# Turned V tiles: meta-token blocks of all eight heads gathered in one SBUF buffer and stored to the V scratch together after the last tile

A Trainium2 kernel in raw Bass, reviewed for correctness before it was run.

## The reference

~~~python
import math
import jax, jax.numpy as jnp
from jax import lax
import numpy as np
D_MODEL = 1024
BATCH = 1
SEQ = 1024
DEPTH = 1
N_META = 16
CHUNK = 64
GDN_HEADS = 8
GDN_DK = 128
GDN_DV = 128
GDN_CONV = 4
RET_HEADS = 4
RET_DK = 256
RET_DV = 256
D_FF = 2816
FFN_CONV = 3
ROPE_BASE = 10000.0
EPS = 1e-6
GDN_QK = GDN_HEADS * GDN_DK
GDN_V = GDN_HEADS * GDN_DV
RET_QK = RET_HEADS * RET_DK
RET_V = RET_HEADS * RET_DV
IN_WIDTHS = (GDN_QK, GDN_QK, GDN_V, GDN_V, GDN_HEADS, GDN_HEADS,
             RET_QK, RET_QK, RET_V, RET_V, D_MODEL, D_MODEL)
D_IN = sum(IN_WIDTHS)
SPLIT_IDX = tuple(int(i) for i in np.cumsum(IN_WIDTHS)[:-1])
kernel_name = 'hybrid_gdn_retention_convffn_meta'
def rmsnorm(x, g):
    xf = x.astype(jnp.float32)
    y = xf * lax.rsqrt(jnp.mean(xf * xf, axis=-1, keepdims=True) + EPS)
    return (y * g.astype(jnp.float32)).astype(x.dtype)
def causal_dwconv(x, w):
    K, C = w.shape
    return lax.conv_general_dilated(
        x, w[:, None, :].astype(x.dtype), window_strides=(1,), padding=[(K - 1, 0)],
        dimension_numbers=('NWC', 'WIO', 'NWC'), feature_group_count=C)
def l2norm(x):
    return x * lax.rsqrt(jnp.sum(x * x, axis=-1, keepdims=True) + EPS)
def rotary(x, pos):
    half = x.shape[-1] // 2
    inv = 1.0 / (ROPE_BASE ** (jnp.arange(half, dtype=jnp.float32) / half))
    ang = pos[:, None] * inv[None, :]
    cos = jnp.cos(ang)[None, :, None, :]
    sin = jnp.sin(ang)[None, :, None, :]
    x1, x2 = x[..., :half], x[..., half:]
    return jnp.concatenate([x1 * cos - x2 * sin, x2 * cos + x1 * sin], axis=-1)
def to_chunks(t, pad):
    widths = [(0, 0), (pad, 0)] + [(0, 0)] * (t.ndim - 2)
    t = jnp.pad(t, widths)
    B, Lp = t.shape[0], t.shape[1]
    t = t.reshape((B, Lp // CHUNK, CHUNK) + t.shape[2:])
    perm = (0, 3, 1, 2) + tuple(range(4, t.ndim))
    return t.transpose(perm)
def from_chunks(o, pad):
    N, B, H, C, d = o.shape
    o = o.transpose(1, 0, 3, 2, 4).reshape(B, N * C, H, d)
    return o[:, pad:]
def gated_delta_chunked(q, k, v, log_g, beta):
    L = q.shape[1]
    pad = (-L) % CHUNK
    dk = q.shape[-1]
    q = to_chunks(q * (dk ** -0.5), pad)
    k = to_chunks(k, pad)
    v = to_chunks(v, pad)
    beta = to_chunks(beta, pad)
    G = jnp.cumsum(to_chunks(log_g, pad), axis=-1)
    tril = jnp.asarray(np.tril(np.ones((CHUNK, CHUNK), dtype=bool)))
    strict = jnp.asarray(np.tril(np.ones((CHUNK, CHUNK), dtype=bool), -1))
    diff = G[..., :, None] - G[..., None, :]
    decay = jnp.where(tril, jnp.exp(jnp.where(tril, diff, 0.0)), 0.0)
    kb = k * beta[..., None]
    M = jnp.where(strict, jnp.einsum('bhncd,bhnsd->bhncs', kb, k) * decay, 0.0)
    eye = jnp.eye(CHUNK, dtype=M.dtype)
    T = lax.linalg.triangular_solve(eye + M, jnp.broadcast_to(eye, M.shape),
                                    left_side=True, lower=True, unit_diagonal=True)
    u = jnp.einsum('bhncs,bhnsd->bhncd', T, v * beta[..., None])
    w = jnp.einsum('bhncs,bhnsd->bhncd', T, kb * jnp.exp(G)[..., None])
    attn = jnp.einsum('bhncd,bhnsd->bhncs', q, k) * decay
    q_dec = q * jnp.exp(G)[..., None]
    G_last = G[..., -1]
    k_dec = k * jnp.exp(G_last[..., None] - G)[..., None]
    g_last = jnp.exp(G_last)
    def step(S, xs):
        u_c, w_c, a_c, qd_c, kd_c, gl_c = xs
        v_new = u_c - jnp.einsum('bhcd,bhde->bhce', w_c, S)
        o_c = jnp.einsum('bhcd,bhde->bhce', qd_c, S) + jnp.einsum('bhcs,bhse->bhce', a_c, v_new)
        S = S * gl_c[..., None, None] + jnp.einsum('bhcd,bhce->bhde', kd_c, v_new)
        return S, o_c
    xs = tuple(jnp.moveaxis(t, 2, 0) for t in (u, w, attn, q_dec, k_dec, g_last))
    B, H = q.shape[0], q.shape[1]
    S0 = jnp.zeros((B, H, dk, v.shape[-1]), jnp.float32)
    _, o = lax.scan(step, S0, xs)
    return from_chunks(o, pad)
def retention_chunked(q, k, v):
    H = q.shape[2]
    dk = q.shape[-1]
    lg = jnp.log(1.0 - 2.0 ** (-5.0 - jnp.arange(H, dtype=jnp.float32)))
    L = q.shape[1]
    pad = (-L) % CHUNK
    q = to_chunks(q, pad)
    k = to_chunks(k * (dk ** -0.5), pad)
    v = to_chunks(v, pad)
    idx = jnp.arange(CHUNK, dtype=jnp.float32)
    tril = jnp.asarray(np.tril(np.ones((CHUNK, CHUNK), dtype=bool)))
    dmask = jnp.where(tril, jnp.exp((idx[:, None] - idx[None, :]) * lg[:, None, None]), 0.0)
    inner = jnp.einsum('bhncs,bhnse->bhnce',
                       jnp.einsum('bhncd,bhnsd->bhncs', q, k) * dmask[None, :, None], v)
    q_dec = q * jnp.exp((idx[None, :] + 1.0) * lg[:, None])[None, :, None, :, None]
    k_dec = k * jnp.exp((CHUNK - 1.0 - idx[None, :]) * lg[:, None])[None, :, None, :, None]
    g_chunk = jnp.exp(CHUNK * lg)[None, :, None, None]
    def step(S, xs):
        in_c, qd_c, kd_c, v_c = xs
        o_c = in_c + jnp.einsum('bhcd,bhde->bhce', qd_c, S)
        S = S * g_chunk + jnp.einsum('bhcd,bhce->bhde', kd_c, v_c)
        return S, o_c
    xs = tuple(jnp.moveaxis(t, 2, 0) for t in (inner, q_dec, k_dec, v))
    S0 = jnp.zeros((q.shape[0], H, dk, v.shape[-1]), jnp.float32)
    _, o = lax.scan(step, S0, xs)
    return from_chunks(o, pad)
def mixer_block(hn, pos, w_in, conv_w, a_log, dt_bias, gdn_norm, w_out):
    B, L, _ = hn.shape
    f32 = jnp.float32
    proj = hn @ w_in.astype(hn.dtype)
    gq, gk, gv, gz, ga, gb, rq, rk, rv, rg, gate_a, gate_b = jnp.split(proj, SPLIT_IDX, axis=-1)
    qkv = jax.nn.silu(causal_dwconv(jnp.concatenate([gq, gk, gv], axis=-1), conv_w))
    gq, gk, gv = jnp.split(qkv.astype(f32), (GDN_QK, 2 * GDN_QK), axis=-1)
    gq = l2norm(gq.reshape(B, L, GDN_HEADS, GDN_DK))
    gk = l2norm(gk.reshape(B, L, GDN_HEADS, GDN_DK))
    gv = gv.reshape(B, L, GDN_HEADS, GDN_DV)
    beta = jax.nn.sigmoid(gb.astype(f32))
    log_g = -jnp.exp(a_log.astype(f32)) * jax.nn.softplus(ga.astype(f32) + dt_bias.astype(f32))
    o_a = gated_delta_chunked(gq, gk, gv, log_g, beta)
    o_a = o_a * lax.rsqrt(jnp.mean(o_a * o_a, axis=-1, keepdims=True) + EPS) * gdn_norm.astype(f32)
    y_a = (o_a * jax.nn.silu(gz.astype(f32).reshape(B, L, GDN_HEADS, GDN_DV))).reshape(B, L, GDN_V)
    rq = rotary(rq.astype(f32).reshape(B, L, RET_HEADS, RET_DK), pos)
    rk = rotary(rk.astype(f32).reshape(B, L, RET_HEADS, RET_DK), pos)
    o_b = retention_chunked(rq, rk, rv.astype(f32).reshape(B, L, RET_HEADS, RET_DV))
    o_b = o_b * lax.rsqrt(jnp.mean(o_b * o_b, axis=-1, keepdims=True) + EPS)
    y_b = jax.nn.silu(rg.astype(f32)) * o_b.reshape(B, L, RET_V)
    y = jax.nn.sigmoid(gate_a.astype(f32)) * y_a + jax.nn.sigmoid(gate_b.astype(f32)) * y_b
    return y.astype(hn.dtype) @ w_out.astype(hn.dtype)
def conv_ffn(hn, w_up, conv_w, conv_b, w_down):
    u = causal_dwconv(hn @ w_up.astype(hn.dtype), conv_w) + conv_b.astype(hn.dtype)
    a, b = jnp.split(u, 2, axis=-1)
    return (jax.nn.silu(a) * b) @ w_down.astype(hn.dtype)
def setup_inputs(seed: int = 0) -> dict:
    key = jax.random.key(seed)
    ks = jax.random.split(key, 16)
    f32 = jnp.float32
    nrm = lambda k, shape, s: jax.random.normal(k, shape, f32) * s
    dt = jnp.exp(jax.random.uniform(ks[6], (DEPTH, GDN_HEADS), f32, math.log(1e-3), math.log(1e-1)))
    return {
        'x': nrm(ks[0], (BATCH, SEQ, D_MODEL), 1.0),
        'meta': nrm(ks[1], (N_META, D_MODEL), 1.0),
        'norm1': 1.0 + nrm(ks[2], (DEPTH, D_MODEL), 0.02),
        'w_in': nrm(ks[3], (DEPTH, D_MODEL, D_IN), D_MODEL ** -0.5),
        'gdn_conv_w': nrm(ks[4], (DEPTH, GDN_CONV, 2 * GDN_QK + GDN_V), GDN_CONV ** -0.5),
        'gdn_a_log': jnp.log(jax.random.uniform(ks[5], (DEPTH, GDN_HEADS), f32, 1.0, 16.0)),
        'gdn_dt_bias': dt + jnp.log(-jnp.expm1(-dt)),
        'gdn_norm': 1.0 + nrm(ks[7], (DEPTH, GDN_DV), 0.02),
        'w_out': nrm(ks[8], (DEPTH, D_MODEL, D_MODEL), D_MODEL ** -0.5),
        'norm2': 1.0 + nrm(ks[9], (DEPTH, D_MODEL), 0.02),
        'w_ffn_up': nrm(ks[10], (DEPTH, D_MODEL, 2 * D_FF), D_MODEL ** -0.5),
        'ffn_conv_w': nrm(ks[11], (DEPTH, FFN_CONV, 2 * D_FF), FFN_CONV ** -0.5),
        'ffn_conv_b': nrm(ks[12], (DEPTH, 2 * D_FF), 0.02),
        'w_ffn_down': nrm(ks[13], (DEPTH, D_FF, D_MODEL), D_FF ** -0.5),
        'norm_f': 1.0 + nrm(ks[14], (D_MODEL,), 0.02),
    }
def reference(x, meta, norm1, w_in, gdn_conv_w, gdn_a_log, gdn_dt_bias, gdn_norm, w_out,
              norm2, w_ffn_up, ffn_conv_w, ffn_conv_b, w_ffn_down, norm_f):
    B = x.shape[0]
    h = jnp.concatenate(
        [jnp.broadcast_to(meta.astype(x.dtype)[None], (B, N_META, D_MODEL)), x], axis=1)
    pos = jnp.arange(h.shape[1], dtype=jnp.float32)
    for layer in range(DEPTH):
        h = h + mixer_block(rmsnorm(h, norm1[layer]), pos, w_in[layer], gdn_conv_w[layer],
                            gdn_a_log[layer], gdn_dt_bias[layer], gdn_norm[layer], w_out[layer])
        h = h + conv_ffn(rmsnorm(h, norm2[layer]), w_ffn_up[layer], ffn_conv_w[layer],
                         ffn_conv_b[layer], w_ffn_down[layer])
    h = rmsnorm(h, norm_f)
    return h[:, N_META:]
_drawn_inputs = setup_inputs
def setup_inputs(seed=0):
    import zlib
    import numpy as np
    out = dict(_drawn_inputs(seed))
    spreads = {}
    factors = {'norm1': 3.116, 'gdn_norm': 8.0, 'norm2': 10.973, 'ffn_conv_b': 22.117, 'norm_f': 23.601}
    for name, (base, spread) in spreads.items():
        noise = np.random.default_rng([zlib.crc32(name.encode()), seed]).standard_normal(out[name].shape)
        drawn = base * np.exp(spread * noise) if base else spread * noise
        out[name] = __import__('jax').numpy.asarray(drawn.astype(out[name].dtype))
    for name, factor in factors.items():
        out[name] = (out[name] * factor).astype(out[name].dtype)
    return out
~~~

## The kernel before

This version passed the check below.

Parts that the change does not touch are left out, as marked.

~~~python
import math
from contextlib import ExitStack
import numpy as np
import concourse.bass as bass
from concourse import mybir
F32 = mybir.dt.float32
F32R = mybir.dt.float32r
ACT = mybir.ActivationFunctionType
ALU = mybir.AluOpType
AX = mybir.AxisListType
SB_BASE, SB_BYTES = 16512, 212832
P = 128
D = 1024
KC = D // P
SEQ = 1024
META = 16
CH = 128
NCH = 9
FRONT = 4
T = FRONT + META + SEQ
TW = NCH * CH
PAD = TW - META - SEQ
LEAD = TW - T
N3 = T // 3
GH = 8
RH = 4
HALF = 128
D_FF = 2816
FT = D_FF // P
GCONV = 4
FCONV = 3
EPS = 1e-6
SLOTS = 2
C_COL = FRONT + META - (FCONV - 1)
C_W = T - C_COL
C_N = C_W // 3
H2 = 516
HP = H2 // 2
XPAD = 2 * H2 - C_W
J0 = 3
NPAIR = FT - J0
KH = FT // 2
NDOWN = 7 * KH
DW, DA, DIN, DEARLY = 8, 8, 3, 3
TAIL = 4
# ... lines 46 to 49 left out
T_ROT, T_K, T_RV, T_Q, T_V, T_ZB, T_ZA, T_END = 0, 16, 24, 32, 40, 48, 64, 80
T_UP = T_END + KC
T_ALL = T_UP + 2 * FT
IN_STARTS = ([c + P * n for c in (RQ0, RK0) for n in range(8)]
# ... lines 54 to 56 left out
PAR_GCONV = 0
PAR_N1 = PAR_GCONV + GCONV * 24
PAR_N2 = PAR_N1 + KC
PAR_GN = PAR_N2 + KC
PAR_FCONV = PAR_GN + 1
PAR_FB = PAR_FCONV + FCONV * 2 * FT
PAR_NF = PAR_FB + 2 * FT
PAR_W = PAR_NF + KC
PAR_A = PAR_FCONV
C_ID = 0
C_ONES = C_ID + P
C_EPS = C_ONES + P
C_EPSQ = C_EPS + 1
C_HEAD = C_EPSQ + 1
C_TRIU = C_HEAD
C_UPTO = C_TRIU + P
C_BELOW = C_UPTO + P
C_L5 = C_BELOW + P
C_RDEC = C_L5 + 64
C_RROW = C_RDEC + RH * CH
C_RCOL = C_RROW + RH * CH
C_BLK = C_RCOL + RH
C_W_ALL = C_BLK + 4
RV_STEPS = ([(0, 512, (c,)) for c in range(9)]
            + [(512, 256, c) for c in ((0,), (1,), (2, 3), (4, 5), (6,), (7,), (8,))]
            + [(768, 256, c) for c in ((0,), (1,), (2,), (3, 4), (5,), (6,), (7,), (8,))])
RV_A, RV_B, RV_C = 3 * T_RV, 3 * T_RV + 9, 3 * T_RV + 16
S_RQ, S_RV, S_K, S_Q, S_V = 0, 16, 24, 32, 40
S_N = 48
BATCH = 4
NBATCH = 3
B32 = 32
INV_STEPS = 2 + 2 * (B32 - 1)
Q_EPS = EPS * P * P
def shape_constants():
# ... lines 92 to 114 left out
    rope = np.zeros((P, 2, T))
    rope[:, :, FRONT:] = np.stack([np.cos(ang), np.sin(ang)], 1)
    return c.astype(np.float32), rope.astype(np.float32)
def project_block(pe, psum, bank, wh, wl, xh, xl, k, col, n):
# ... lines 119 to 331 left out
def third_columns(t, j):
# ... lines 333 to 336 left out
    if T_K <= t:
        return (FRONT, FRONT + 348, FRONT + 694)[j], (348, 346, 346)[j]
    return N3 * j, N3
def stores_before(t):
# ... lines 341 to 343 left out
def program(nc, io, sc, out):
    with ExitStack() as ctx:
# ... lines 346 to 352 left out
        def sem(name):
            return ctx.enter_context(nc.semaphore("f1_" + name))
        psum = ctx.enter_context(nc.psum_tensor("a_psum", [P, 8, 512], F32))
        arena = ctx.enter_context(nc.sbuf_tensor("arena", [P, SB_BYTES // 4], F32))
# ... lines 357 to 360 left out
        wh, wl = ([x[:, s, :, :] for s in range(SLOTS)] for x in (wh2, wl2))
        post = [sb(f"post{s}", [P, T]) for s in range(5)]
        par = sb("a_par", [P, PAR_A])
        y = sb("y", [P, KC, T])
# ... lines 365 to 370 left out
        gtmp = sb("gates_work", [P, NCH, 2 * GH])
        gabs = sb("gates_abs", [P, NCH, GH])
        gcum = sb("gates_cum", [P, NCH * GH])
        ext = sb("ext", [P, 10 * 1024 + 512])
        post += [sb(f"post{s}", [P, T]) for s in (5, 6)]
        o_hi, o_lo = sb("o_hi", [P, GH, P], F32R), sb("o_lo", [P, GH, P], F32R)
        row_bytes = 4 * T
# ... lines 378 to 424 left out
        ts_two = sb("act_sum2", [P, 512], over=set_at[0] + 30 * D)
        raw, acc, st = post[0:2], post[2], post[3:5]
        spare = post[5:7]
        LOG_G, BETA, NBEG, EGL, KDEC, MB, NK = (slice(n * GH, n * GH + GH) for n in range(7))
        def tile8(flat):
# ... lines 430 to 432 left out
        def erow(at, n=1024):
            return tile8(ext[:, at:at + n])
        def brow(n):
            return tile8(post[n][:, 0:1024])
        def wr(t):
            return (erow(4096) if t in (1, T_RV, T_RV + 2) else erow(5120) if t in (2, T_RV + 1) else w_raw[:, :, :])
# ... lines 439 to 444 left out
        def w_parts(t):
# ... lines 446 to 450 left out
            return [wh[t % 2][:, :, :], wl[t % 2][:, :, :]]
        zero, rms = ext[:, 0:1024], ext[:, 6144:6144 + T]
        grows = ext[0:NCH * GH, 3200:3328]
        rope = ext[:, 1024:1024 + 2 * T].rearrange("p (a t) -> p a t", a=2)
        abT = y[:, 0:2, :].rearrange("p k t -> p (k t)")[:, 0:TW]
        ab_w = ext[:, 3328:3328 + KC * B32].rearrange("p (k g) -> p k g", k=KC)
        rkds, rqd, r_osq, r_ro, r_ost = (yrow(0), yrow(7)), *(yrow(n) for n in (2, 3, 4, 5))
        rvs = (yrow(1), erow(2048))
        xtmp = y[:, 6, 0:256]
        r_in = erow(0, 2048)
        rS = ext[:, 3072:5120].rearrange("p (h a e) -> p h a e", h=RH, a=2)
        rsc = erow(5120, 512)
        mg, mk, md = (erow(0), erow(1024)), (erow(2048), erow(3072)), (brow(5), brow(6))
        comp, mb, xb, xc, xt = (ext[:, 5632 + 1024 * n:6656 + 1024 * n] for n in range(5))
        mbv, xbv = (x.rearrange("p (a b) -> p a b", a=B32) for x in (mb, xb))
        dk, dq, dv, dg, at = (yrow(0), yrow(1)), (yrow(2), yrow(3)), yrow(4), yrow(5), (yrow(6), yrow(7))
        o_sq, o_ro = (brow(5), brow(4)), brow(6)
        dm5, dm6, dxe, dx, dxt = ext[:, 0:512], ext[64:128, 512:1024], ext[:, 1024:1536], ext[:, 1536:2048], (erow(2048), erow(3072))
        dm5, dm6 = (x.rearrange("p (h c) -> p h c", c=64) for x in (dm5, dm6))
        dxe, dx = (x.rearrange("p (i c) -> p i c", c=P) for x in (dxe, dx))
        vb, kd = (erow(4096), erow(5120)), (erow(6144), erow(7168))
        vnew, S = erow(8192), erow(9216)
        dQ = ext[:, 10240:10496].rearrange("p (i c) -> p i c", c=64)
        dxc = [cst[:, C_RDEC + 512 * n:C_RDEC + 512 * n + 512].rearrange("p (a h s) -> p a h s", a=2, h=GH)
               for n in range(2)]
# ... lines 476 to 483 left out
        stored = [sem(f"stored{s}") for s in range(2)]
        d_rope, d_conv, a_silu, d_vt, vt_st = (sem(n) for n in ("d_rope", "d_conv", "a_silu", "d_vt", "vt_st"))
        rv_stored, rv_ld = ([sem(f"{n}{s}") for s in range(2)] for n in ("rv_stored", "rv_ld"))
        pe_ab, ab_step, rows_out, grow_stored, ab_tile = (sem(n) for n in (
# ... lines 488 to 527 left out
            return 16 * (NCH + (j + 1 if j < KH else KH + 3 * (j + 1 - KH)))
        U_MADE, U_USED, C11_DONE, P5_TAKEN, C22_DONE, C12_DONE = 1, 4, 5, 6, 7, 8
        def split_index(t):
            return t + 1 if t < T_UP + 2 else t + 8
        LOWS = (0, 2, 3, 1, 4, 5, 6)
        def part_of(n):
            return KC + LOWS.index(n) + 1
        def low_of(n):
            return KC + LOWS.index(n) + 1
        def product_order(i):
            return LOWS if i == 0 else tuple(range(7))
        def made(i, n):
            return 7 * i + product_order(i).index(n) + 1
        def pair_in(i):
            return w_in[1 + i % 2], 16 * ((3, 2)[i % 2] + i // 2 + 1)
        def x_sum_of(n):
            return KC + 2 + n
        o_sqd, o_sum, o_ss, o_rms, out_d, out_st = (sem(n) for n in (
            "o_sqd", "o_sum", "o_ss", "o_rms", "out_d", "out_st"))
        block = ctx.enter_context(nc.Block())
        plan = front_plan()
        def const(at, n):
            return cst[:, at:at + n]
        ident, ones = const(C_ID, P), const(C_ONES, P)
        eps, epsq = const(C_EPS, 1), const(C_EPSQ, 1)
        rt, rt0 = ([ext[:, at + w * n:at + w * n + w] for n in range(2)] for at, w in ((7680, 1024), (9728, B32)))
        kt, kt0 = ext[:, 8704:9728], ext[:, 9728:9760]
        vt, vt0 = post[6][:, 0:1024], gabs[:, 0:4, :].rearrange("p c g -> p (c g)")
        def heads(g):
            return slice(4 * g, 4 * g + 4)
        def four(bank):
            return psum[:, bank, :].rearrange("p (h c) -> p h c", c=P)
        XSS = ((0, 0, 20, 532), (1, 0, 532, 1044), (2, 348, 0, 20))
        def two_banks(bank):
            return psum[:, bank:bank + 2, :].rearrange("p b c -> p (b c)")
        def seen(c):
            return slice(CH - B32, CH) if c == 0 else slice(0, CH)
        def row(tab):
            return tab.rearrange("p (o c) -> p o c", o=1)
        def col(tab):
            return tab.rearrange("p (h o) -> p h o", o=1)
        def weights_of(t):
            if t in (T_RV + 4, T_RV + 5):
                return io["w_in"][T_RV + 4 + t % 2]
            return io["w_in"][t] if t < T_END else io["w_out"][t - T_END] if t < T_UP else io["w_up"][t - T_UP]
        sq, ssq, rbc = (post[0][:, 0:C_W], post[1][:, 0:C_W]), post[3][:, 0:C_W], post[4][:, 0:C_W]
        u_out = [x[:, 0:2 * H2] for x in post[0:2]]
        def out_bank(m):
            return 2 + 3 * (m % 2)
        def acc_of(j, s):
            return post[2 + (j + s) % 2 if j < J0 or s == 0 else 4][:, 0:SEQ]
        def quarter(i, n):
            raw_, sums = u_raw[i % 2], u_sum[i % 2]
            return (raw_[:, 0, 0:4, :], sums[:, 1, :, :], sums[:, 0, :, :], sums[:, 2, :, :], raw_[:, 0, 4:8, :],
                    sums[:, 3, :, :], raw_[:, 1, 4:8, :])[n]
# ... lines 583 to 593 left out
        def quad(mh, nh):
            at0 = XPAD + FCONV - 1 + 512 * nh
            return res[:, 4 * mh:4 * mh + 4, at0:at0 + 512]
        def out_cols(m, n):
            at0 = XPAD + FCONV - 1 + (512, 0, 256)[n]
            return res[:, m, at0:at0 + (512, 256, 256)[n]]
        def roots_at(n):
            return psum[:, 4 + n, 0:(512, 256, 256)[n]]
# ... lines 602 to 610 left out
        def _(sp):
            mix = sc["mix"].rearrange("s p c -> p s c")
            oa, ob = (sc[n].rearrange("s p c -> p s c") for n in ("oa", "ob"))
            def store(t, slot, done, count):
                sp.wait_ge(done, count)
                sp.dma_start(sc["mix"][slot, :, LEAD:TW], st[t % 2][:, :]).then_inc(stored[t % 2], 16)
            def store_turned(into, n, big, small, turned, count, done):
                sp.wait_ge(turned, count)
                for g in range(4):
                    at0 = P * n + B32 * g
                    sp.dma_start(into[1:NCH, :, at0:at0 + B32].rearrange("c (b p) s -> p (c b) s", p=B32),
                                 big[B32 * g:B32 * g + B32, :].rearrange("p (b s) -> p b s", s=B32)).then_inc(done, 16)
                    sp.dma_start(into[0, PAD:CH, at0:at0 + B32], small[B32 * g:B32 * g + META, :]).then_inc(done, 16)
            def stored_up_to(t):
                for n in range(2):
                    sp.wait_ge(stored[n], 16 * (8 + sum(1 for m in (*range(T_K, T_RV), *range(T_Q, T_V))
                                                        if m <= t and m % 2 == n)))
            for step in plan:
                kind, a = step[0], step[1:]
                if kind == "intro":
# ... lines 631 to 642 left out
                    sp.dma_start(mix[:, :, 0:LEAD],
                                 row(zero[:, 0:LEAD]).broadcast_to((P, S_N, LEAD))).then_inc(zero_done, 16)
                    sp.dma_start(sc["vt"][0, 0:PAD, :], zero[0:PAD, :]).then_inc(zero_done, 16)
                    sp.dma_start(sc["kt"][0, 0:PAD, :], zero[0:PAD, :]).then_inc(zero_done, 16)
                    for n in ("rvt", "rkt"):
                        sp.dma_start(sc[n][0, 0:PAD, :], zero[0:PAD, :]).then_inc(zero_done, 16)
                elif kind == "load":
                    t = a[0]
# ... lines 651 to 656 left out
                    store(1, S_RQ + 2 * i + 1, d_rope, 6 * i + 6)
                elif kind == "rturn":
                    for n in range(2 * a[0] - 8, 2 * a[0] - 6):
                        store_turned(sc["rkt"], n, rt[n % 2], rt0[n % 2], d_rt, 2 * n + 2, rt_st)
                elif kind == "rvstore":
                    u = a[0]
                    at0, n, chunks = RV_STEPS[u - RV_A]
                    sp.wait_ge(evac, u + 1)
                    if len(chunks) == 1:
                        c, rows_ = chunks[0], META if chunks[0] == 0 else CH
                        sp.dma_start(sc["rvt"][c, CH - rows_:CH, at0:at0 + n], rv_st[0:rows_, u % 2, 0:n]
                                     ).then_inc(rv_stored[u % 2], 16)
                    else:
                        sp.dma_start(sc["rvt"][chunks[0]:chunks[0] + 2, :, at0:at0 + n].rearrange("c p n -> p c n"),
                                     rv_st[:, u % 2, :].rearrange("p (c n) -> p c n", c=2)).then_inc(rv_stored[u % 2], 16)
                elif kind == "ab" and a[0] == 2:
                    sp.wait_ge(rows_out, 1)
                    sp.dma_start(sc["grow"], grows[:, :]).then_inc(grow_stored, 16)
                elif kind == "silu":
                    t = a[0]
                    if t < T_V:
                        store(t, S_K + t - T_K if t < T_RV else S_Q + t - T_Q, a_silu, convs_before(t) + 1)
                elif kind == "kturn":
                    n = a[0] - T_K
                    store_turned(sc["kt"], n, kt, kt0, d_kt, 2 * n + 2, kt_st)
                elif kind == "vturn":
                    n = a[0] - T_V
                    store_turned(sc["vt"], n, vt, vt0, d_vt, 2 * n + 2, vt_st)
                elif kind == "r_load":
                    c = a[0]
                    if c == 0:
                        stored_up_to(T_Q - 1)
                        sp.wait_ge(zero_done, 80)
                        sp.wait_ge(pe_kk, 2 * NCH)
                        sp.wait_ge(p_prep, 2 * NCH)
                    else:
                        sp.wait_ge(pe_rsc, c)
                        sp.wait_ge(p_rqd, c)
                    sp.dma_start(r_in, mix[:, S_RQ:S_RQ + 16, c * CH:c * CH + CH]).then_inc(r_ld, 16)
                    if c == 0:
                        for n in range(2):
                            sp.wait_ge(rv_stored[n], 16 * 12)
                        sp.wait_ge(units_done, 3 * T_Q)
                    elif c >= 2:
                        sp.wait_ge(pe_rst, 4 * (c - 1))
                        sp.wait_ge(pe_ro, c - 1)
                    sp.dma_start(rvs[c % 2].rearrange("p h c -> p (h c)"), sc["rvt"][c]).then_inc(rv_ld[c % 2], 16)
                    if c == 0:
                        sp.wait_ge(rt_st, 16 * 8 * KC)
                    if c + 1 < NCH:
                        sp.dma_start(rkds[c % 2].rearrange("p h c -> p (h c)"), sc["rkt"][c]).then_inc(rv_ld[c % 2], 16)
                elif kind == "r_ss":
                    c = a[0]
                    sp.wait_ge(d_ron, c + 1)
                    sp.dma_start(ob[:, :, c * CH:c * CH + CH], r_ost).then_inc(ob_st, 16)
# ... lines 712 to 773 left out
                    sp.dma_start(dm5.rearrange("p h (n b) -> p (h n) b", b=B32), sc["m"][c].rearrange(
                        "p h (n t b) -> p t (h n) b", t=2, b=B32)[:, 0, :, :]).then_inc(m_ld, 16)
                    sp.dma_start(dm6[:, :, :], sc["m"][c][64:128, :, 0:64]).then_inc(m_ld, 16)
                elif kind == "dl_d":
                    c = a[0]
                    if c > 1:
                        sp.wait_ge(pe_lev, lev(c - 1, 4))
                    else:
                        sp.wait_ge(zero_set, 2)
                    for odd in range(2):
                        for n in range(2):
                            rows_, to = slice(B32 * n, B32 * n + B32), slice(64 * odd + B32 * n, 64 * odd + B32 * n + B32)
                            sp.dma_start(dx[to, :, to], sc["x"][c // BATCH, rows_, 256 * (c % BATCH):256 * (c % BATCH) + 256]
                                         .rearrange("p (i q s) -> p q i s", q=2, s=B32)[:, odd, :, :]).then_inc(db_ld, 16)
                elif kind == "dl_k":
                    c = a[0]
                    if c >= 2:
                        sp.wait_ge(pe_su, 2 * (c - 1))
                    elif c == 0:
                        sp.wait_ge(kt_st, 16 * 8 * KC)
                        sp.wait_ge(d_tout, 2 * NBATCH)
                    sp.dma_start(kd[c % 2].rearrange("p h c -> p (h c)"), sc["kt"][c]).then_inc(kd_ld, 16)
                elif kind == "dl_v":
                    c = a[0]
                    if c:
                        sp.wait_ge(d_vb, 2 * c)
                    else:
                        sp.wait_ge(vt_st, 16 * 8 * KC)
                        sp.wait_ge(d_ron, NCH)
                    sp.dma_start(dv.rearrange("p h c -> p (h c)"), sc["vt"][c]).then_inc(v_ld, 16)
                elif kind == "on":
                    c = a[0]
                    sp.wait_ge(d_on, c + 1)
                    sp.dma_start(oa[:, :, c * CH:c * CH + CH], o_ro).then_inc(oa_st, 16)
                elif kind == "oload":
                    n = a[0]
                    i = n % 8
                    if n:
                        sp.wait_ge(d_gate, gate_base(n - 1) + 3)
                    if n < 8:
                        sp.wait_ge(ob_st, 16 * NCH)
                        sp.wait_ge(d_vt, 2 * KC)
                        sp.dma_start(post[3][:, 0:C_W], sc["ob"][i, :, LEAD + C_COL:TW]).then_inc(o_ld, 16)
                    else:
                        sp.wait_ge(oa_st, 16 * NCH)
                        sp.dma_start(post[3][:, 0:C_W], sc["oa"][i, :, LEAD + C_COL:TW]).then_inc(o_ld, 16)
                        if n > 8:
                            sp.wait_ge(d_gate, gate_base(n))
                        sp.wait_ge(yb_st, 16 * 8)
                        sp.dma_start(post[4][:, 0:C_W], sc["yb"][i]).then_inc(yb_ld, 16)
                elif kind == "gate" and a[0] < 8:
                    n = a[0]
                    sp.wait_ge(d_gate, gate_base(n + 1))
                    sp.dma_start(sc["yb"][n], post[2][:, 0:C_W]).then_inc(yb_st, 16)
                elif kind == "h_load":
                    m = a[0]
# ... lines 830 to 923 left out
            for n in range(3):
                at0, w = ((512, 512), (0, 256), (256, 256))[n]
                for m in range(KC):
                    sp.wait_ge(out_d, KC * n + m + 1)
                    sp.dma_start(out[m * P:m * P + P, at0:at0 + w], out_cols(m, n)).then_inc(out_st, 16)
            sp.wait_ge(out_st, 16 * 3 * KC)
        @block.tensor
        def _(pe):
# ... lines 932 to 935 left out
            for step in plan:
                kind, a = step[0], step[1:]
                if kind == "proj":
                    t, j = a
                    u = 3 * t + j
                    if T_RV <= t < T_Q:
                        pe.wait_ge(w_lo, T_RV + (4 if u < RV_B else 6 if u < RV_C else 8))
                        pe.wait_ge(evac, u - 1)
                        at0, n, chunks = RV_STEPS[u - RV_A]
                        for i, c in enumerate(chunks):
                            rows_ = META if c == 0 else CH
                            x0 = FRONT if c == 0 else FRONT + META + CH * (c - 1)
                            for k in range(KC):
                                hi, lo = ((x[:, k, :] for x in va) if u < RV_B else (x[:, :, k, :] for x in vb1)
# ... lines 950 to 959 left out
                    else:
                        pe.wait_ge(evac, 3 * T_K - 3 if t == T_K + 1 and j < 2 else u - 1)
                    at0, n = third_columns(t, j)
                    for k in range(KC):
                        for part, (w, x) in enumerate(((wh[t % 2], xh), (wh[t % 2], xl), (wl[t % 2], xh))):
                            mm = pe.matmul(psum[:, u % 2, 0:n], w[:, k, :], x[:, k, at0:at0 + n],
                                           start=(k == 0 and part == 0), stop=(k == KC - 1 and part == 2))
                    mm.then_inc(units_done, 1)
# ... lines 968 to 977 left out
                elif kind == "intro":
# ... lines 979 to 992 left out
                    pe.wait_ge(d_xss, KC - 1)
                    for bank, at0, c0, c1 in XSS:
                        mm = pe.matmul(psum[:, bank, at0:at0 + c1 - c0], ones, post[4][:, c0:c1], start=True, stop=True)
                    mm.then_inc(pe_xss, 1)
                    first_two(1, range(KC // 2, KC))
# ... lines 998 to 1305 left out
        def _(act):
# ... lines 1307 to 1311 left out
            LNEXP, SILU, SIGMOID = "natural_log_exp_and_others", "silu_and_others", "sigmoid_and_others"
# ... lines 1313 to 1328 left out
            for step in plan:
                kind, a = step[0], step[1:]
                if kind == "intro":
# ... lines 1332 to 1334 left out
                    for k in range(KC):
# ... lines 1336 to 1340 left out
                        if k >= 4:
                            act.wait_ge(d_xss, k - 4 if k > 4 else 1)
                        act.activation(post[k % 4][:, :], y[:, k, :], ACT.Square).then_inc(a_xsq, 1)
                    act.wait_ge(consts_in, 16)
                    act.activation(ones_r[:, :], ones, ACT.Copy)
# ... lines 1346 to 1416 left out
                elif kind == "ab":
                    table(LNEXP)
                    turned = psum[:, 7, 0:NCH * 2 * GH].rearrange("p (c g) -> p c g", c=NCH)
                    if a[0] == 0:
                        act.wait_ge(ab_step, 1)
                        act.activation(gtmp[:, :, GH:2 * GH], turned[:, :, GH:2 * GH], ACT.Exp,
                                       scale=-1.0).then_inc(ab_step, 1)
                        act.activation(gabs[:, :, :], gtmp[:, :, 0:GH], ACT.Abs).then_inc(ab_step, 1)
                        act.wait_ge(ab_step, 3)
                        act.activation(gabs[:, :, :], gabs[:, :, :], ACT.Exp, scale=-1.0).then_inc(ab_step, 1)
                        act.wait_ge(ab_step, 4)
                        act.activation(gabs[:, :, :], gabs[:, :, :], ACT.Ln, bias=1.0).then_inc(ab_step, 1)
                        act.activation(rate[:, :], arow[:, 0, :], ACT.Exp).then_inc(ab_step, 1)
                    elif a[0] == 1:
# ... lines 1431 to 1439 left out
                elif kind == "silu":
# ... lines 1441 to 1450 left out
                    else:
                        act.wait_ge(d_vt, 2 * (t - 2 - T_V) + 2)
                    act.activation(st[t % 2][:, FRONT:T], acc[:, 0:T - FRONT], ACT.Silu).then_inc(a_silu, 1)
                elif kind == "r_out":
                    c = a[0]
# ... lines 1456 to 1564 left out
            def first_tap(j, s):
# ... lines 1566 to 1586 left out
                if s == 0 and j >= 2:
                    act.wait_ge(act_st[j % 2], 16 * (j // 2))
                at0 = j + FT * s
                act.activation(acc_of(j, s), src, ACT.Identity,
                               bias=par2[:, PAR_FB - PAR_FCONV + at0:PAR_FB - PAR_FCONV + at0 + 1],
                               scale=par2[:, at0:at0 + 1]).then_inc(tap0, 1)
            def gate_silu(j):
                act.wait_ge(conv, 4 * j + 2)
# ... lines 1595 to 1685 left out
        def _(dve):
# ... lines 1687 to 1694 left out
            for step in plan:
                kind, a = step[0], step[1:]
                if kind == "intro":
                    split_low(0)
                    dve.wait_ge(params_in, 16)
                    def sum_squares(k):
                        dve.wait_ge(a_xsq, k + 1)
                        if k > 1:
                            dve.wait_ge(d_xss, k - 1)
                        dve.tensor_tensor(post[4][:, :], post[4][:, :] if k > 1 else post[0][:, :], post[k % 4][:, :],
                                          ALU.add).then_inc(d_xss, 1)
                    for k in range(KC):
# ... lines 1707 to 1726 left out
                elif kind == "rope":
# ... lines 1728 to 1741 left out
                    dve.wait_ge(stored[0], 16 * i)
                    dve.tensor_tensor(st[0][:, :], acc[:, :], spare[0][:, :], ALU.subtract).then_inc(d_rope, 1)
                    dve.wait_ge(d_rope, 6 * i + 4)
                    dve.tensor_tensor(acc[:, :], raw[1][:, :], cos, ALU.mult).then_inc(d_rope, 1)
                    dve.wait_ge(d_rope, 6 * i + 5)
                    dve.wait_ge(stored[1], 16 * i)
                    dve.tensor_tensor(st[1][:, :], acc[:, :], spare[1][:, :], ALU.add).then_inc(d_rope, 1)
                elif kind == "abw":
                    dve.wait_ge(consts_in, 16)
# ... lines 1751 to 1761 left out
                elif kind == "rturn":
# ... lines 1763 to 1765 left out
                    for e in range(2):
                        dve.transpose(rt[e], st[e][:, FRONT + META:T]).then_inc(d_rt, 1)
                        dve.transpose(rt0[e], st[e][:, FRONT:FRONT + B32]).then_inc(d_rt, 1)
                elif kind == "conv":
                    t = a[0]
                    q = convs_before(t)
                    tile = t - T_K + 8 if t < T_RV else t - T_Q if t < T_V else t - T_V + 16
                    n = T - FRONT
                    dve.wait_ge(evac, 3 * t + 3)
                    dve.wait_ge(a_silu, q)
# ... lines 1776 to 1784 left out
                elif kind == "ab":
                    turned = psum[:, 7, 0:NCH * 2 * GH].rearrange("p (c g) -> p c g", c=NCH)
                    if a[0] == 0:
# ... lines 1788 to 1792 left out
                        dve.tensor_scalar(gtmp[:, :, GH:2 * GH], gtmp[:, :, GH:2 * GH], 1.0, None,
                                          ALU.add).then_inc(ab_step, 1)
                        dve.scalar_tensor_tensor(out=gabs[:, :, :], in0=gtmp[:, :, 0:GH], scalar=0.0, in1=gabs[:, :, :],
                                                 op0=ALU.max, op1=ALU.add).then_inc(ab_step, 1)
                        dve.wait_ge(ab_step, 8)
                        dve.reciprocal(gates[:, :, BETA], gtmp[:, :, GH:2 * GH]).then_inc(ab_step, 1)
                        dve.tensor_tensor(gtmp[:, :, 0:GH], gabs[:, :, :],
                                          rate[:, :].rearrange("p (a g) -> p a g", a=1).broadcast_to((P, NCH, GH)),
                                          ALU.mult).then_inc(ab_step, 1)
                        dve.wait_ge(ab_step, 10)
                        dve.tensor_scalar(gates[:, :, LOG_G], gtmp[:, :, 0:GH], -1.0, None, ALU.mult).then_inc(ab_step, 1)
                        dve.wait_ge(ab_step, 11)
                        dve.memset(gates[0:PAD, 0, LOG_G], 0.0).then_inc(ab_step, 1)
                    elif a[0] == 1:
                        dve.wait_ge(pe_ab, 2)
# ... lines 1808 to 1918 left out
                elif kind == "l5r":
# ... lines 1920 to 1928 left out
                    for odd in range(2):
                        at0 = 64 * odd
                        dve.transpose(dx[at0 + B32:at0 + 64, :, at0:at0 + B32], psum[at0:at0 + B32, 5, 0:256].rearrange(
                            "p (i n c) -> p i n c", n=2, c=B32)[:, :, 0, :]).then_inc(d_t6, 1)
                elif kind == "l6r":
                    c = a[0]
                    dve.wait_ge(pe_lev, lev(c, 4))
                    for odd in range(2):
                        dve.tensor_copy(dxt[c % 2][0:64, odd::2, 64:128],
                                        psum[64 * odd:64 * odd + 64, 4, 0:256].rearrange("p (i c) -> p i c", c=64)
                                        ).then_inc(d_x6, 1)
                elif kind == "kturn":
                    t = a[0]
                    n = t - T_K
                    dve.wait_ge(a_silu, convs_before(t) + 1)
                    if n == 0:
                        dve.wait_ge(x_split, 2 * KC)
                        dve.wait_ge(rt_st, 16 * 8 * KC)
                    dve.wait_ge(kt_st, 16 * 8 * n)
                    dve.transpose(kt, st[t % 2][:, FRONT + META:T]).then_inc(d_kt, 1)
                    dve.transpose(kt0, st[t % 2][:, FRONT:FRONT + B32]).then_inc(d_kt, 1)
                elif kind == "vturn":
                    t = a[0]
                    n = t - T_V
                    dve.wait_ge(a_silu, convs_before(t) + 1)
                    if n == 0:
                        dve.wait_ge(a_comp, 4 * NCH)
                        dve.wait_ge(m_st[0], 16 * (NCH // 2))
                    dve.wait_ge(vt_st, 16 * 8 * n)
                    dve.transpose(vt, st[t % 2][:, FRONT + META:T]).then_inc(d_vt, 1)
                    dve.transpose(vt0, st[t % 2][:, FRONT:FRONT + B32]).then_inc(d_vt, 1)
                elif kind == "tv":
                    c = a[0]
                    if c >= 2:
                        dve.wait_ge(pe_T, 2 * (c - 1))
                    if c == 0:
                        dve.wait_ge(d_nk, 6 * NCH + 2)
                        dve.wait_ge(p_inv, INV_STEPS * NBATCH)
                    dve.wait_ge(v_ld, 16 * (c + 1))
                    for g in range(2):
                        dve.tensor_tensor(vb[c % 2][:, heads(g), :], dv[:, heads(g), :],
                                          col(gates[:, c, GH + 4 * g:GH + 4 * g + 4]).broadcast_to((P, 4, CH)),
                                          ALU.mult).then_inc(d_vb, 1)
                elif kind == "tk":
                    c = a[0]
                    dve.wait_ge(kd_ld, 16 * (c + 1))
                    for g in range(2):
                        dve.tensor_tensor(kd[c % 2][:, heads(g), :], kd[c % 2][:, heads(g), :],
                                          col(gates[:, c, 4 * GH + 4 * g:4 * GH + 4 * g + 4]).broadcast_to((P, 4, CH)),
                                          ALU.mult).then_inc(d_kd, 1)
                elif kind == "ks":
                    c = a[0]
                    dve.wait_ge(d_vb, 2 * c + 2)
                    for g in range(2):
                        dve.wait_ge(pe_kS, 2 * (c - 1) + g + 1)
                        for h in range(4 * g, 4 * g + 4):
                            ins = dve.scalar_tensor_tensor(out=vb[c % 2][:, h, :], in0=four(2 + g)[:, h % 4, :],
                                                           scalar=gates[:, c, 2 * GH + h:2 * GH + h + 1],
# ... lines 1987 to 2020 left out
                elif kind == "gate":
# ... lines 2022 to 2033 left out
                    dve.wait_ge(o_ld, 16 * (n + 1))
                    dve.tensor_tensor(gated, gated, post[3][:, 0:C_W], ALU.mult).then_inc(d_gate, 1)
                    if n >= 8:
                        dve.wait_ge(d_gate, base + 3)
                        dve.wait_ge(yb_ld, 16 * (n - 7))
                        dve.tensor_tensor(gated, gated, post[4][:, 0:C_W], ALU.add).then_inc(d_gate, 1)
                elif kind == "ysplit":
                    y_lows(a[0])
# ... lines 2042 to 2081 left out
            def taps(j, s):
                for k in range(1, FCONV):
                    if k == 1:
                        dve.wait_ge(tap0, 2 * j + s + 1)
                    else:
                        dve.wait_ge(conv, 4 * j + 2 * s + 1)
                    at0, c0 = j + FT * s + 2 * FT * k, k if j < J0 else k + XPAD
                    dve.scalar_tensor_tensor(out=acc_of(j, s), in0=u_out[s][:, c0:c0 + SEQ], scalar=par2[:, at0:at0 + 1],
                                             in1=acc_of(j, s), op0=ALU.mult, op1=ALU.add).then_inc(conv, 1)
            def gate_product(j):
# ... lines 2092 to 2287 left out
        def _(pool):
# ... lines 2289 to 2294 left out
            for step in plan:
# ... lines 2296 to 2368 left out
                elif kind == "qk":
# ... lines 2370 to 2376 left out
                    elif c == 1:
                        pool.wait_ge(d_vt, 2 * KC)
                    pool.tensor_tensor(o_sq[c % 2], dq[c % 2], dq[c % 2], ALU.mult).then_inc(p_q, 1)
                    pool.wait_ge(a_eg, c + 1)
# ... lines 2381 to 2406 left out
INPUTS = ("x", "meta", "norm1", "w_in", "gdn_conv_w", "gdn_a_log", "gdn_dt_bias", "gdn_norm", "w_out", "norm2",
          "w_ffn_up", "ffn_conv_w", "ffn_conv_b", "w_ffn_down", "norm_f")
def layer(nc, io, out):
    sc = {
        "mix": nc.dram_tensor("mix_scratch", (S_N, P, TW), F32, kind="Internal").ap(),
        "oa": nc.dram_tensor("oa_scratch", (GH, P, TW), F32, kind="Internal").ap(),
        "ob": nc.dram_tensor("ob_scratch", (GH, P, TW), F32, kind="Internal").ap(),
        "hres": nc.dram_tensor("residual_scratch", (KC, P, SEQ), F32, kind="Internal").ap(),
        "act": nc.dram_tensor("act_scratch", (FT, P, SEQ), F32, kind="Internal").ap(),
        "ws": nc.dram_tensor("down_sums", (4, KH, P, 512), F32, kind="Internal").ap(),
        "ts": nc.dram_tensor("act_sums", (4, KH, P, 512), F32, kind="Internal").ap(),
        "yb": nc.dram_tensor("yb_scratch", (GH, P, C_W), F32, kind="Internal").ap(),
        "rvt": nc.dram_tensor("rvt_scratch", (NCH, P, D), F32, kind="Internal").ap(),
        "vt": nc.dram_tensor("vt_scratch", (NCH, P, D), F32, kind="Internal").ap(),
        "rkt": nc.dram_tensor("rkt_scratch", (NCH, P, D), F32, kind="Internal").ap(),
        "kt": nc.dram_tensor("kt_scratch", (NCH, P, D), F32, kind="Internal").ap(),
        "grow": nc.dram_tensor("grow_scratch", (NCH * GH, P), F32, kind="Internal").ap(),
        "m": nc.dram_tensor("m_scratch", (NCH, P, GH, P), F32, kind="Internal").ap(),
        "x": nc.dram_tensor("x_scratch", (NBATCH, P, 1024), F32, kind="Internal").ap(),
        "xt": nc.dram_tensor("xt_scratch", (NBATCH, P, 1024), F32, kind="Internal").ap(),
# ... lines 2427 to 2456 left out
def kernel(**inputs):
# ... lines 2458 to 2463 left out
    io = {n[3:]: nc.dram_tensor(n, a.shape, mybir.dt.from_np(a.dtype), kind="ExternalInput").ap()
          for n, a in arrays.items()}
    out = nc.dram_tensor("out_0", (D, SEQ), F32, kind="ExternalOutput").ap()
# ... lines 2467 to 2470 left out
~~~

## The change

Each V tile is transposed in 32x32 blocks. Its 16 meta-token rows used to be stored with four small DMAs per tile, through a 32-column buffer that every tile reused. The change gives each of the eight tiles its own 32 columns of a 256-column `vt0` in `ext`, and writes all meta rows with four DMAs after the last tile. This cuts the V stores from 64 to 36 DMAs, and each turn now waits only for the stores of the large `vt` buffer.

~~~diff
--- before.py
+++ after.py
@@ -551,9 +551,9 @@
         ident, ones = const(C_ID, P), const(C_ONES, P)
         eps, epsq = const(C_EPS, 1), const(C_EPSQ, 1)
         rt, rt0 = ([ext[:, at + w * n:at + w * n + w] for n in range(2)] for at, w in ((7680, 1024), (9728, B32)))
         kt, kt0 = ext[:, 8704:9728], ext[:, 9728:9760]
-        vt, vt0 = post[6][:, 0:1024], gabs[:, 0:4, :].rearrange("p c g -> p (c g)")
+        vt, vt0 = post[6][:, 0:1024], ext[:, 9792:9792 + KC * B32]
         def heads(g):
             return slice(4 * g, 4 * g + 4)
         def four(bank):
             return psum[:, bank, :].rearrange("p (h c) -> p h c", c=P)
@@ -680,9 +680,17 @@
                     n = a[0] - T_K
                     store_turned(sc["kt"], n, kt, kt0, d_kt, 2 * n + 2, kt_st)
                 elif kind == "vturn":
                     n = a[0] - T_V
-                    store_turned(sc["vt"], n, vt, vt0, d_vt, 2 * n + 2, vt_st)
+                    sp.wait_ge(d_vt, 2 * n + 2)
+                    for g in range(4):
+                        at0 = P * n + B32 * g
+                        sp.dma_start(sc["vt"][1:NCH, :, at0:at0 + B32].rearrange("c (b p) s -> p (c b) s", p=B32),
+                                     vt[B32 * g:B32 * g + B32, :].rearrange("p (b s) -> p b s", s=B32)).then_inc(vt_st, 16)
+                    if n == KC - 1:
+                        for g in range(4):
+                            sp.dma_start(sc["vt"][0, PAD:CH, :].rearrange("p (n q s) -> p q n s", n=KC, q=4)[:, g, :, :],
+                                         vt0[B32 * g:B32 * g + META, :].rearrange("p (n s) -> p n s", s=B32)).then_inc(vt_st, 16)
                 elif kind == "r_load":
                     c = a[0]
                     if c == 0:
                         stored_up_to(T_Q - 1)
@@ -797,9 +805,9 @@
                     c = a[0]
                     if c:
                         sp.wait_ge(d_vb, 2 * c)
                     else:
-                        sp.wait_ge(vt_st, 16 * 8 * KC)
+                        sp.wait_ge(vt_st, 16 * 4 * (KC + 1))
                         sp.wait_ge(d_ron, NCH)
                     sp.dma_start(dv.rearrange("p h c -> p (h c)"), sc["vt"][c]).then_inc(v_ld, 16)
                 elif kind == "on":
                     c = a[0]
@@ -1953,11 +1961,11 @@
                     dve.wait_ge(a_silu, convs_before(t) + 1)
                     if n == 0:
                         dve.wait_ge(a_comp, 4 * NCH)
                         dve.wait_ge(m_st[0], 16 * (NCH // 2))
-                    dve.wait_ge(vt_st, 16 * 8 * n)
+                    dve.wait_ge(vt_st, 16 * 4 * n)
                     dve.transpose(vt, st[t % 2][:, FRONT + META:T]).then_inc(d_vt, 1)
-                    dve.transpose(vt0, st[t % 2][:, FRONT:FRONT + B32]).then_inc(d_vt, 1)
+                    dve.transpose(vt0[:, B32 * n:B32 * n + B32], st[t % 2][:, FRONT:FRONT + B32]).then_inc(d_vt, 1)
                 elif kind == "tv":
                     c = a[0]
                     if c >= 2:
                         dve.wait_ge(pe_T, 2 * (c - 1))
~~~

## The check

The check is the build for the chip, then a run in the instruction-level simulator with its race detector on. The run must end, and the outputs must be finite and agree with the reference within bounds. The ways it can end:

A. it passes
B. a data race: two accesses to the same memory (SBUF, PSUM or DRAM) that nothing orders, a PSUM bank conflict among them
C. a semaphore race: a wait that different increments can meet, or an increment or clear that is not ordered with a wait and can change what the wait sees
D. deadlock or hang: instructions wait on each other for ever, whether the build finds the cycle, the simulator stops, or the run times out
E. NaN or inf turns up in an output or on the way
F. wrong values: finite, but they differ from the reference by more than the check allows
G. a read of memory that was never written or still holds another tile's data, or an access out of bounds
H. the build refuses the kernel: no space, an operand or instruction that the hardware rules do not allow, or a check of the builder such as low-precision accumulation
I. the chip stops the program with an error

## The review, before the run

**Where `vt0` now lives.** This is the riskiest part. `ext` has 10752 columns, and `vt0` becomes `ext[:, 9792:9792 + KC * B32]`, columns 9792 to 10048, so it is in bounds. The other views there are:
- `rt0` covers 9728 to 9792 and `kt0` covers 9728 to 9760. Both end before the new buffer.
- `comp, mb, xb, xc, xt` are `ext[:, 5632 + 1024 * n:6656 + 1024 * n]`. For n = 4, `xt` covers 9728 to 10752 and contains all of `vt0`.
- `S = erow(9216)` covers 9216 to 10240 and also contains `vt0`.

`S` looks safe. A chunk's state update needs that chunk's V, and `dl_v` for chunk 0 waits for all of `vt_st`.

**`xt` is doubtful.** It belongs to the 32x32 inversion, which runs in `NBATCH` = 3 batches of `INV_STEPS` = 64 Pool steps. By its name and the `d_tout` count, DVE writes `xc` and `xt` once per batch. DMAs then carry them to `sc["x"]` and `sc["xt"]`.

The only new-buffer guard in `vturn` is inherited: `a_comp >= 4 * NCH` and `m_st[0]`, at n = 0. Those free `md`, meaning `post[6]`, for `vt`. They say nothing about `d_tout`, `p_inv` or completion of the `xt` stores.

All compositions can be done while later batches are still being inverted, because `comp` is refilled as soon as it has been turned into `mb`. `tv` for c = 0, which comes later, still has to wait for `p_inv` at `INV_STEPS * NBATCH`. `dl_k` waits for `d_tout` at `2 * NBATCH`. So the inversion may well be live during the V tiles.

The old placement fits this: `kt` and `kt0` used the `xc`/`xt` bytes, while `vt` and `vt0` went to `post[6]` and `gabs`.

**Both interleavings fail:**
- If a batch's output precedes a turn, the transpose into `vt0[:, B32 * n:B32 * n + B32]` overwrites `xt` while its store may still be reading. DVE program order does not order DVE against that DMA. The Trainium skill's "DMA: Bandwidth & Descriptors" says only the full completion count shows a transfer has landed.
- If an output step falls between turns or after them, it overwrites meta blocks that now must survive until the four DMAs at n = 7. No visible wait on `vt_st` protects them; the visible ones are the next `vturn` and `dl_v`.

The inversion lines are not shown. A store wait placed ahead of the first `vturn` would save the change, but nothing visible suggests one, and the old buffer did not need it.

**Counts.** Each tile issues four big stores. DVE waits for `16 * 4 * n`, exactly what earlier tiles have issued, so partial completions cannot satisfy it. The total is 8 * 4 + 4 = 36 DMAs, 576, equal to `16 * 4 * (KC + 1)`. `d_vt` still rises by two per tile, so ACT's `2 * (t - 2 - T_V) + 2` and the `2 * KC` waits hold. No other visible wait uses the old 1024 total.

**Reuse of `vt`.** The four stores of tile n-1 finish before tile n is transposed. Meta blocks use disjoint columns, so dropping their per-tile wait is right within `vt0` itself.

**Layout.** Partition 32g+i, column 32n+s of `vt0` holds meta time i, channel 128n+32g+s. The destination view `p (n q s) -> p q n s` with q = g gives column 128n+32g+s. Both sides are [16, 8, 32]; `PAD:CH` is 112:128, which is 16 rows. Rows 16 to 31 of each block are never stored, as before.

**Build, initialisation, numerics.** The transpose keeps its [128, 32] fp32 shape and both operands are in SBUF. The DMAs have a contiguous last dimension. Every stored `vt0` element is written first. No arithmetic changes.

**Least trust:** the `vt0` columns inside `xt`, with no wait on the inversion's output or its stores.

Chances: A 0.12, B 0.75, C 0.02, D 0.03, E 0.01, F 0.05, G 0.01, H 0.01, I 0.00.

Forecast: B

## The result

The version failed with a data race.

~~~text
RaceCondition: Single-core race (core 0)
WRITE(ext_70) without proper synchronization with prior op READ(ext_70) that updates f1_x_st to 96, but this WRITE only waited on f1_x_st >= 64. The prior op is SDMA packets on HWDGE queue of SP (qSPDynamicHW) engines 0,1,2,3,4,5,6,7,8,9,10,11,12,13,14,15 (#322 on engine 0).
Prior Instruction I-691 :  SP DMACopy wait:S[f1_d_tout]>=6 out=[dt.float32@xt_scratch_set+262144:[[1024, 128], [1, 1024]]] in=[dt.float32@ext_70_set+9728:[[10752, 128], [1, 1024]]] queue=qSPDynamicHW mode=Copy oob_is_err=True cce_op=AluOpType.bypass single_packet=False ant_dge_precooked=True  update:S[f1_x_st]+=16
Current Instruction I-18917 : DVE StreamTranspose out=[dt.float32@ext_70_set+9856:[[10752, 128], [1, 32]]] in=[dt.float32@post3_57_set+4:[[1044, 128], [1, 32]]]  update:S[f1_d_vt]++1
~~~

## The repair

A later version passed the same check. Against the failing version:

~~~diff
--- before.py
+++ after.py
@@ -546,19 +546,19 @@
             "o_sqd", "o_sum", "o_ss", "o_rms", "out_d", "out_st"))
         block = ctx.enter_context(nc.Block())
         plan = front_plan()
         def const(at, n):
             return cst[:, at:at + n]
         ident, ones = const(C_ID, P), const(C_ONES, P)
         eps, epsq = const(C_EPS, 1), const(C_EPSQ, 1)
         rt, rt0 = ([ext[:, at + w * n:at + w * n + w] for n in range(2)] for at, w in ((7680, 1024), (9728, B32)))
         kt, kt0 = ext[:, 8704:9728], ext[:, 9728:9760]
-        vt, vt0 = post[6][:, 0:1024], ext[:, 9792:9792 + KC * B32]
+        vt, vt0 = post[6][:, 0:1024], ext[:, 5632:5632 + KC * B32]
         def heads(g):
             return slice(4 * g, 4 * g + 4)
         def four(bank):
             return psum[:, bank, :].rearrange("p (h c) -> p h c", c=P)
         XSS = ((0, 0, 20, 532), (1, 0, 532, 1044), (2, 348, 0, 20))
         def two_banks(bank):
             return psum[:, bank:bank + 2, :].rearrange("p b c -> p (b c)")
         def seen(c):
             return slice(CH - B32, CH) if c == 0 else slice(0, CH)
~~~

## Why

The change moves `vt0` into columns that the inversion's output buffer `xt` owns, with no wait for that buffer's last store.

**The overlap.** `comp, mb, xb, xc, xt` are `ext[:, 5632 + 1024 * n:6656 + 1024 * n]`, so `xt` (n = 4) is columns 9728 to 10752. The new `vt0` is `ext[:, 9792:9792 + KC * B32]`, columns 9792 to 10048, wholly inside it. Before the change `vt0` lay in `gabs`, outside `ext`.

**The prior operation in the message.** I-691 is an SP DMA that reads `ext` from column 9728, 1024 wide, which is all of `xt`. It writes `xt_scratch` at offset 262144 = 2 * 128 * 1024, the slot of batch 2, the last of `NBATCH` = 3. It waits for `f1_d_tout` at 6 = 2 * 3 and brings `f1_x_st` to 96. That total fits two 16-count stores per batch.

**The current operation.** I-18917 is a DVE transpose into column 9856 = 9792 + 32 * 2, so it is the `vt0` transpose of tile n = 2. Its input starts at column 4 of `post3`, which is `st[0]` from `FRONT`, as an even tile should be.

**What ordered them.** Nothing did. The message credits the write only with a wait for `f1_x_st >= 64`, two batches' worth. The first-tile guards in `vturn` are `a_comp` at `4 * NCH` and `m_st[0]`. Every turn, the first included, also waits for `a_silu`, and for `vt_st` at `16 * 4 * n`, which is zero for the first. None of them implies that the last `xt` store has finished reading, so the transpose may overwrite bytes that the store has yet to read.

**The repair.** Its single changed line puts `vt0` at `ext[:, 5632:5632 + KC * B32]`, columns 5632 to 5888. These lie in `comp`, outside `xt`, `xc` and `xb`. The conflicting bytes are gone, so this cures the fault rather than hiding it, and the later version passed the whole check.

The visible guards fit the new place. `vturn` for n = 0 waits for `a_comp` at 36, which by its name and count appears to be the end of the compositions into `comp`. The second `vb` buffer, `erow(5120)`, also covers these columns. Its first write, in `tv`, waits for `v_ld`, and `dl_v` for chunk 0 waits for `vt_st` at `16 * 4 * (KC + 1)` before it loads. `rsc` ends exactly at column 5632.

The batched meta stores, the new `vt_st` counts and the per-tile columns of `vt0` are unchanged by the repair, and the repaired version passed, so they are not the fault.

**Not settled.** The lines that read `comp` and write `xt` are left out, so the last read of `comp` before the first `vt0` write rests on the passing run. The message does not say where tiles 0 and 1 fell relative to the last batch's output. If either came before it, that output could also have overwritten a meta block now meant to last until n = 7. A wait for `x_st` at 96 before the first turn was not run, and would also need every batch's output to precede that turn.

## On a chip

Yes, whenever the transpose reaches those bytes before the store has read them: V values would then be stored in `sc["xt"]` in place of part of the last batch's output, and wherever that part is used later (the lines that read `sc["xt"]` are left out) the results would be wrong with no error. That timing is not shown by any run, but the code has no wait against it, and the Trainium skill's "DMA: Bandwidth & Descriptors" gives the full completion count of a DMA's semaphore as the ordering an author has.

## The review in hindsight

The forecast was right, and for the reason the tool reported. The deciding step was checking the shown views of `ext` against columns 9792 to 10048, finding that `xt` "contains all of `vt0`", and then asking what the inherited guards cover: "They say nothing about `d_tout`, `p_inv` or completion of the `xt` stores."

The contrast with the old `gabs` placement supported it. The review also saw that `dl_k` waits for `d_tout` at `2 * NBATCH` and `tv` for `p_inv`, which suggested that the inversion could still be live during the V tiles.

The first of its two interleavings, a transpose overwriting `xt` while its store may still be reading, is the one in the message. The second, an output step overwriting meta blocks, is not shown by the run. The review found no fault in the counts and layout of the batched stores, and the repair left them untouched. No real flaw stands out.

## What to carry to other kernels

When a scratch buffer moves into a shared arena, list every view that covers its new columns, and for each one find the wait that ends its last use, the completion of DMAs that read it included. Guards inherited from the old place were chosen for the old neighbours and may not cover the new ones. When a buffer's contents must now last over several trips instead of one, check the whole longer span against every other writer of those bytes.
